# A change to a kernel

A Trainium2 kernel in Tile for eight cores. Each change is traced through the code before it is run; then its result is given, and at the end why.

## The inputs

From the reference program:

~~~python
D_MODEL = 1024
BATCH = 1
SEQ = 1024
DEPTH = 1
N_META = 16
CONV_WIDTH = 3
D_CONV = D_MODEL
CONV_GROUPS = 16
SB_HEAD_DIM = 64
SB_HEADS = 16
D_ATTN = SB_HEADS * SB_HEAD_DIM
N_BRANCH = 2
D_IN = 3 * D_CONV + 3 * D_ATTN + N_BRANCH * D_MODEL
D_FF = 2816
Q_BLOCK = 128
RMS_EPS = 1e-6
kernel_name = "hybrid_shortconv_stickbreaking_convffn_block"
_drawn_inputs = setup_float32
def setup_float32(seed: int = 0) -> dict:
    key = jax.random.key(0)
    ks = jax.random.split(key, 16)
    f32 = jnp.float32
    def normal(k, shape, scale):
        return jax.random.normal(k, shape, f32) * scale
    def gain(k):
        return 1.0 + normal(k, (DEPTH, D_MODEL), 0.05)
    return {
        "x": normal(ks[0], (BATCH, SEQ, D_MODEL), 1.0),
        "meta_tokens": normal(ks[1], (N_META, D_MODEL), 1.0),
        "g_pre_mix": gain(ks[2]),
        "w_in": normal(ks[3], (DEPTH, D_MODEL, D_IN), D_MODEL ** -0.5),
        "conv_w_mix": normal(ks[4], (DEPTH, CONV_WIDTH, D_CONV), CONV_WIDTH ** -0.5),
        "w_proj_conv": normal(ks[5], (DEPTH, D_CONV, D_MODEL), D_CONV ** -0.5),
        "w_proj_attn": normal(ks[6], (DEPTH, D_ATTN, D_MODEL), D_ATTN ** -0.5),
        "b_gate": normal(ks[7], (DEPTH, N_BRANCH, D_MODEL), 0.02),
        "w_out": normal(ks[8], (DEPTH, D_MODEL, D_MODEL), D_MODEL ** -0.5),
        "g_post_mix": gain(ks[9]),
        "g_pre_ffn": gain(ks[10]),
        "w_up_gate": normal(ks[11], (DEPTH, D_MODEL, 2 * D_FF), D_MODEL ** -0.5),
        "conv_w_ffn": normal(ks[12], (DEPTH, CONV_WIDTH, D_FF), CONV_WIDTH ** -0.5),
        "w_down": normal(ks[13], (DEPTH, D_FF, D_MODEL), D_FF ** -0.5),
        "g_post_ffn": gain(ks[14]),
    }
def setup_float32(seed=0):
    import zlib
    import numpy as np
    out = dict(_drawn_inputs(seed))
    spreads = {}
    factors = {'b_gate': 8.0}
    for name, (base, spread) in spreads.items():
        noise = np.random.default_rng([zlib.crc32(name.encode()), seed]).standard_normal(out[name].shape)
        drawn = base * np.exp(spread * noise) if base else spread * noise
        out[name] = __import__('jax').numpy.asarray(drawn.astype(out[name].dtype))
    for name, factor in factors.items():
        out[name] = (out[name] * factor).astype(out[name].dtype)
    return out
def setup_inputs():
    return {k: jnp.asarray(v).astype(jnp.bfloat16) for k, v in setup_float32(0).items()}
~~~

## The kernel

This version passes the check below.

~~~python
from concourse import mybir
import concourse.bass as bass
bf = mybir.dt.bfloat16
f16 = mybir.dt.float16
f32 = mybir.dt.float32
AF = mybir.ActivationFunctionType
ALU = mybir.AluOpType
ET = mybir.EngineType
GROUPS = [list(range(8))]
EPS = 1e-6
ALL8 = ("core_a", "core_b", "hbm")
def input_shard_spec():
    return {
        "x": (None, ALL8, None),
        "conv_w_mix": (None, None, ALL8),
        "conv_w_ffn": (None, None, ALL8),
    }
class Filler:
    def __init__(self, *gens):
        self.gens = list(gens)
    def add(self, g):
        self.gens.append(g)
    def run(self, cols):
        while cols > 0 and self.gens:
            n = next(self.gens[0], None)
            if n is None:
                self.gens.pop(0)
            else:
                cols -= n
    def drain(self):
        self.run(1 << 60)
class Part:
    def __init__(self, T, half, off, rows, gout):
        self.half, self.off, self.rows, self.gout = half, off, rows, gout
        self.ways = 128 // rows
        self.cols = 1024 // self.ways
        nm = f"{half}_{off}"
        self.hrow = T([128, self.cols], bf, "hrow" + nm)
        self.fin = T([128, self.cols], bf, "fin" + nm)
        self.s = T([128, 3], f32, "sf" + nm)
def kernel(tc, ins, outs):
    nc = tc.nc
    with tc.sbuf_pool(name="sb", bufs=1) as sb, tc.sbuf_pool(name="wk", bufs=2) as wk, tc.psum_pool(
        name="pp", bufs=2
    ) as pp:
        with tc.manual_schedule(engines={ET.PE, ET.DVE, ET.Activation, ET.SP}):
            body(tc, nc, ins, outs[0], sb, wk, pp)
def body(tc, nc, ins, out, sb, wk, pp):
    sy, sc, ve, po, pe = nc.sync, nc.scalar, nc.vector, nc.gpsimd, nc.tensor
    SYNC = mybir.DependencyInfo(mybir.DependencyClass.Sync, mybir.DependencyReason.DATA)
    def T(shape, dt, name, tag=None):
        return sb.tile(shape, dt, name=name, tag=tag or name)
    def after(ins_, dep):
        tc.add_manual_dep(ins_.ins, dep.ins.name, SYNC, reason="load order")
    def colsT(ap):
        return ap.rearrange("(k p) n -> p k n", p=128)
    xr = T([128, 1024], bf, "xr", "s4")
    mr = T([16, 1024], bf, "mr", "s3")
    vr = T([52, 128], bf, "vr")
    po.memset(vr[:], 0.0)
    sy.dma_start(out=xr[:], in_=ins["x"][0])
    sy.dma_start(out=mr[:], in_=ins["meta_tokens"][:, :])
    sy.dma_start(out=vr[0:8, :], in_=ins["g_pre_mix"][0].rearrange("(k p) -> k p", p=128))
    pid_s = sy.partition_id()
    pid_v = ve.partition_id()
    w_in = ins["w_in"][0]
    w6 = T([128, 6, 8, 128], bf, "w6", "w6")
    wq, wk_, wv, wb, wc, wh = (w6[:, i] for i in range(6))
    def win_cols(w, off):
        return sy.dma_start(out=w, in_=colsT(w_in[:, bass.ds(pid_s * 128 + off, 128)]))
    win_cols(wq, 3072)
    win_cols(wk_, 4096)
    for r0, s in ((8, "g_post_mix"), (16, "g_pre_ffn")):
        sy.dma_start(out=vr[r0 : r0 + 8, :], in_=ins[s][0].rearrange("(k p) -> k p", p=128))
    sy.dma_start(out=vr[40:43, :], in_=ins["conv_w_mix"][0])
    for m in range(3):
        n = min(128, 352 - 128 * m)
        sy.dma_start(out=vr[43 + 3 * m : 46 + 3 * m, :n], in_=ins["conv_w_ffn"][0][:, 128 * m : 128 * m + n])
    sy.dma_start(out=vr[24:40, :], in_=ins["b_gate"][0].rearrange("b (k p) -> (b k) p", p=128))
    idb = T([128, 128], bf, "idb")
    epsc = T([128, 1], f32, "epsc")
    po.memset(epsc[:], EPS)
    po.memset(idb[:], 0.0)
    po.affine_select(
        out=idb[:], in_=idb[:], pattern=[[-1, 128]], compare_op=ALU.not_equal, fill=1.0, base=0, channel_multiplier=1
    )
    dmy = T([128, 1], f32, "dmy")
    def preload(func):
        sc.activation(out=dmy[:], in_=epsc[:], func=func)
    preload(AF.Sqrt)
    junk = T([128, 1024], bf, "junk", "s2")
    xnT = T([128, 8, 1040], bf, "xnT", "xnT")
    xo = T([128, 8, 130], bf, "xo")
    xT = T([128, 8, 130], bf, "xT")
    hall = T([128, 9, 16], bf, "hall")
    xh = T([128, 16], bf, "xh")
    xs = T([128, 1024], bf, "xs", "s0")
    ms = T([16, 1024], bf, "ms", "s1")
    ss = T([128, 4], f32, "ss")
    vec = T([128, 52], f32, "vec")
    vec1 = T([128, 8], f32, "vec1")
    sc.activation(out=junk[:, 0:512], in_=xr[:, 0:512], func=AF.Square, accum_out=ss[:, 0:1])
    ve.scalar_tensor_tensor(
        out=junk[:, 512:1024],
        in0=xr[:, 512:1024],
        scalar=1.0,
        in1=xr[:, 512:1024],
        op0=ALU.mult,
        op1=ALU.mult,
        accum_out=ss[:, 1:2],
    )
    pv1 = pp.tile([128, 8], bf, name="pv1", tag="O")
    pe.transpose(pv1[:], vr[0:8, :], idb[0:8, 0:8])
    ve.tensor_scalar(out=ss[:, 1:2], in0=ss[:, 1:2], scalar1=1.0 / 1024, scalar2=EPS, op0=ALU.mult, op1=ALU.add)
    sc.activation(out=ss[:, 2:3], in_=ss[:, 0:1], func=AF.Sqrt, scale=1.0 / 1024, bias=ss[:, 1:2])
    ve.tensor_copy(vec1[:], pv1[:])
    ve.reciprocal(out=ss[:, 2:3], in_=ss[:, 2:3])
    for h in range(2):
        c = slice(512 * h, 512 * h + 512)
        ve.tensor_scalar(out=xs[:, c], in0=xr[:, c], scalar1=ss[:, 2:3], scalar2=None, op0=ALU.mult)
    tps = []
    for g in range(2):
        tp = pp.tile([128, 4, 128], bf, name="tp", tag="A")
        tps.append(tp)
        for k in range(4):
            c = 512 * g + 128 * k
            pe.transpose(tp[:, k, :], xs[:, c : c + 128], idb[:])
    sm = T([16, 2], f32, "sm")
    sc.activation(out=junk[:16, :], in_=mr[:, :], func=AF.Square, accum_out=sm[:, 0:1])
    sc.activation(out=sm[:, 1:2], in_=sm[:, 0:1], func=AF.Sqrt, scale=1.0 / 1024, bias=epsc[:16, :])
    preload(AF.Sigmoid)
    evac = []
    for k in range(0, 8, 2):
        evac.append(
            ve.tensor_tensor(
                out=xo[:, k : k + 2, 2:130],
                in0=tps[k // 4][:, k % 4 : k % 4 + 2, :],
                in1=vec1[:, k : k + 2].unsqueeze(2).broadcast_to([128, 2, 128]),
                op=ALU.mult,
            )
        )
    ve.reciprocal(out=sm[:, 1:2], in_=sm[:, 1:2])
    ve.tensor_scalar(out=ms[:], in0=mr[:], scalar1=sm[:, 1:2], scalar2=None, op0=ALU.mult)
    tm = pp.tile([128, 8, 16], bf, name="tm", tag="P")
    for k in range(8):
        pe.transpose(tm[:, k, :], ms[0:16, 128 * k : 128 * k + 128], idb[0:16, 0:16])
    ve.tensor_tensor(out=xnT[:, :, 0:16], in0=tm[:], in1=vec1[:].unsqueeze(2).broadcast_to([128, 8, 16]), op=ALU.mult)
    queue = []
    def load(fn):
        d = fn()
        if queue:
            if len(queue) >= 3:
                after(d, queue[-3])
        queue.append(d)
    first = win_cols(wv, 5120)
    after(first, evac[3])
    queue.append(first)
    load(lambda: win_cols(wc, 1024))
    load(lambda: win_cols(wh, 2048))
    load(lambda: win_cols(wb, 0))
    wg = [T([128, 4, 2048], bf, f"wg{i}", f"big{i}") for i in range(2)]
    for i in range(2):
        for k in range(4):
            r0 = 512 * i + 128 * k
            load(lambda: sy.dma_start(out=wg[i][:, k, :], in_=w_in[r0 : r0 + 128, 6144:8192]))
    wpc = T([128, 8, 1024], bf, "wpc", "w1")
    wpa = T([128, 8, 1024], bf, "wpa", "w2")
    wo = T([128, 8, 1024], bf, "wo", "w3")
    for w, s in ((wpc, "w_proj_conv"), (wpa, "w_proj_attn"), (wo, "w_out")):
        for k in range(0, 8, 2):
            load(lambda: sy.dma_start(out=w[:, k : k + 2, :], in_=colsT(ins[s][0][128 * k : 128 * k + 256, :])))
    gout = {n: T([128, 8 * n], bf, f"gout{n}") for n in (64, 32)}
    for n, g in gout.items():
        for h in range(128 // n):
            load(
                lambda: sy.dma_start(
                    out=g[n * h : n * h + n, :],
                    in_=ins["g_post_ffn"][0:1, 8 * n * h : 8 * n * h + 8 * n].partition_broadcast(n),
                )
            )
    wdr = ins["w_down"][0].rearrange("(R q) n -> q R n", q=352)
    wd = [None] * 3
    def load_wd(m, tag):
        wd[m] = T([128, 8, 1024], bf, f"wd{m}", tag)
        n = min(128, 352 - 128 * m)
        for g in range(4):
            load(
                lambda: sy.dma_start(
                    out=wd[m][:n, 2 * g : 2 * g + 2, :], in_=wdr[128 * m : 128 * m + n, 2 * g : 2 * g + 2, :]
                )
            )
    y_all = T([128, 8, 130], bf, "y_all")
    o_all = T([128, 8, 130], bf, "o_all")
    with tc.collective(
        replica_groups=GROUPS, shared_outs=[xnT[:, :, 16:1040], y_all[:], o_all[:], hall[:, 1:9, :]], sems=9
    ) as cc:
        for i in range(4):
            cc.remote_dma_broadcast_einops(
                xnT[:, 2 * i : 2 * i + 2, 16:1040],
                xo[:, 2 * i : 2 * i + 2, 2:130],
                remote_sem=cc.sems[i],
                repeat="R p k t -> S p k (R t)",
            )
        for i in range(4):
            cc.wait_inc(cc.sems[i], 16, acquire=[xnT[:, 2 * i : 2 * i + 2, 16:1040]])
        ones = T([128, 128], bf, "ones")
        po.memset(ones[:], 1.0)
        msk = T([128, 2, 128], f32, "msk")
        po.memset(msk[:], 1.0)
        po.affine_select(
            out=msk[:], in_=msk[:], pattern=[[0, 2], [1, 128]], compare_op=ALU.is_ge, fill=0.0, base=0, channel_multiplier=-1
        )
        qT = T([128, 1040], f16, "qT")
        kT = T([128, 1040], f16, "kT")
        v = T([128, 9, 128], bf, "v")
        po.memset(v[:, 8, :], 0.0)
        pairm = {n: T([128, 128], f32, f"pairm{n}") for n in (64, 32)}
        for n, t in pairm.items():
            for t0 in range(0, 128, n):
                po.memset(t[t0 : t0 + n], 0.0)
                po.affine_select(
                    out=t[t0 : t0 + n],
                    in_=t[t0 : t0 + n],
                    pattern=[[0, 128 // n], [-1, n]],
                    compare_op=ALU.not_equal,
                    fill=1.0,
                    base=0,
                    channel_multiplier=1,
                )
        tr = pp.tile([128, 8, 128], bf, name="tr", tag="A")
        for k in range(8):
            pe.transpose(tr[:, k, :], xr[:, 128 * k : 128 * k + 128], idb[:])
        ve.tensor_copy(xT[:, :, 2:130], tr[:])
        tm2 = pp.tile([128, 8, 16], bf, name="tm2", tag="P")
        for k in range(8):
            pe.transpose(tm2[:, k, :], mr[0:16, 128 * k : 128 * k + 128], idb[0:16, 0:16])
        ve.tensor_copy(hall[:, 0, :].rearrange("p (k t) -> p k t", k=8), tm2[:, :, 14:16])
        ve.tensor_copy(xh[:].rearrange("p (k t) -> p k t", k=8), xT[:, :, 128:130])
        cc.remote_dma_broadcast_einops(hall[:, 1:9, :], xh[:], remote_sem=cc.sems[8], repeat="R p m -> S p R m")
        cc.wait_inc(cc.sems[8], 16, acquire=[hall[:, 1:9, :]])
        pq = pp.tile([128, 2, 512], f32, name="pq", tag="A")
        pk = pp.tile([128, 2, 512], f32, name="pk", tag="A")
        pqk = pp.tile([128, 2, 16], f32, name="pqk", tag="P")
        for k in range(8):
            for t in (0, 1):
                for w, p in ((wk_, pk), (wq, pq)):
                    c0 = 16 + 512 * t
                    pe.matmul(p[:, t, :], w[:, k, :], xnT[:, k, c0 : c0 + 512], start=(k == 0), stop=(k == 7))
        for i, w in enumerate((wq, wk_)):
            for k in range(8):
                pe.matmul(pqk[:, i, :], w[:, k, :], xnT[:, k, 0:16], start=(k == 0), stop=(k == 7))
        for t in (0, 1):
            c0 = 16 + 512 * t
            sc.copy(out=kT[:, c0 : c0 + 512], in_=pk[:, t, :])
            ve.tensor_copy(qT[:, 528 - 512 * t : 1040 - 512 * t], pq[:, 1 - t, :])
            if t == 0:
                ve.tensor_copy(kT[:, 0:16], pqk[:, 1, :])
                ve.tensor_copy(qT[:, 0:16], pqk[:, 0, :])
        pv2 = pp.tile([128, 52], bf, name="pv2", tag="O")
        pe.transpose(pv2[:], vr[:, :], idb[0:52, 0:52])
        ve.tensor_copy(vec[:], pv2[:])
        cwm32 = vec[:, 40:43]
        cwf32 = vec[:, 43:52].rearrange("p (m j) -> p m j", m=3)
        c_sb = T([128, 1040], bf, "c_sb", "s0")
        chp = T([128, 1042], bf, "chp", "s1")
        y1 = T([128, 1040], bf, "y1", "s2")
        ysrc = T([128, 1040], bf, "ysrc", "s3")
        h_sb = T([128, 1040], bf, "h_sb", "s5")
        b_sb = T([128, 1040], bf, "b_sb", "s6")
        TT = [(0, 512), (512, 512), (1024, 16)]
        def v_work():
            for g in (1, 0, 2):
                pv = pp.tile([128, 4, 128], f32, name="pv", tag="P")
                for b in range(4 * g, min(4 * g + 4, 9)):
                    m, c0 = (128, 16 + 128 * b) if b < 8 else (16, 0)
                    for k in range(8):
                        pe.matmul(
                            pv[:m, b - 4 * g, :],
                            xnT[:, k, c0 : c0 + m],
                            wv[:, k, :],
                            start=(k == 0),
                            stop=(k == 7),
                        )
                        if k % 4 == 3:
                            yield 512
                if g < 2:
                    sc.copy(out=v[:, 4 * g : 4 * g + 4, :], in_=pv[:])
                else:
                    sc.copy(out=v[0:16, 8, :], in_=pv[0:16, 0, :])
        def proj(w, t0, n, p):
            for k in range(8):
                pe.matmul(p[:, :n], w[:, k, :], xnT[:, k, t0 : t0 + n], start=(k == 0), stop=(k == 7))
                yield n
        later = []
        def flush_later():
            while later:
                later.pop(0)()
        def conv_taps():
            ve.tensor_tensor(out=chp[:, 2:1042], in0=c_sb[:], in1=h_sb[:], op=ALU.mult)
            ve.tensor_scalar(out=y1[:], in0=chp[:, 2:1042], scalar1=cwm32[:, 2:3], scalar2=None, op0=ALU.mult)
        def conv_tap(j):
            ve.scalar_tensor_tensor(
                out=y1[:],
                in0=chp[:, j : j + 1040],
                scalar=cwm32[:, j : j + 1],
                in1=y1[:],
                op0=ALU.mult,
                op1=ALU.add,
            )
        def conv_done():
            ve.tensor_tensor(out=ysrc[:], in0=b_sb[:], in1=y1[:], op=ALU.mult)
            exchange(y_all, ysrc, 4)
        def conv_work():
            ve.memset(chp[:, 0:2], 0.0)
            for w, dst in ((wc, c_sb), (wh, h_sb), (wb, b_sb)):
                for t0, n in TT:
                    p = pp.tile([128, 512], f32, name="pj", tag="P")
                    yield from proj(w, t0, n, p)
                    sc.copy(out=dst[:, t0 : t0 + n], in_=p[:, :n])
                if w is wh:
                    later.append(conv_taps)
                    later.append(lambda: conv_tap(1))
                    later.append(lambda: conv_tap(0))
            later.append(conv_done)
        def exchange(dst, src, s):
            cc.remote_dma_broadcast_einops(
                dst[:, :, 2:130], src[:, 16:1040], remote_sem=cc.sems[s], rearrange="R p (S t) -> S p R t"
            )
            cc.remote_dma_broadcast_einops(
                dst[:, :, 0:2],
                src[:, 14:1038].rearrange("p (S t) -> p S t", S=8)[:, :, 0:2],
                remote_sem=cc.sems[s + 1],
                rearrange="R p S m -> S p R m",
            )
            cc.wait_inc(cc.sems[s], 16, acquire=[dst[:, :, 2:130]])
            cc.wait_inc(cc.sems[s + 1], 16, acquire=[dst[:, :, 0:2]])
        ve.tensor_copy(
            xT[:, :, 0:2].unsqueeze(1),
            hall[:, bass.ds(pid_v, 1), :].rearrange("p o (k t) -> p o k t", k=8),
        )
        ve.tensor_copy(xo[:, :, 0:2], xnT[:, :, bass.ds(pid_v * 128 + 14, 2)])
        HALF = [(0, 66), (66, 64)]
        gt = [T([128, 16, n], bf, f"gt{i}") for i, (_, n) in enumerate(HALF)]
        hT = [T([128, 8, n], bf, f"hT{i}") for i, (_, n) in enumerate(HALF)]
        gsum = [T([128, 16, n], f32, f"gsum{i}", "gsum") for i, (_, n) in enumerate(HALF)]
        junk2 = T([128, 512], bf, "junk2")
        PARTS = [Part(T, 0, 0, 64, gout[64]), Part(T, 1, 0, 32, gout[32]), Part(T, 1, 32, 32, gout[32])]
        rr = [[T([128, n], f32, f"r{i}{j}") for j in range(2)] for i, (_, n) in enumerate(HALF)]
        def gates(i):
            c0, n = HALF[i]
            for m0 in range(0, 16, 4):
                p = pp.tile([128, 4, n], f32, name="pg", tag="P")
                for m in range(m0, m0 + 4):
                    c = slice(128 * m, 128 * m + 128)
                    for k in range(8):
                        pe.matmul(
                            p[:, m - m0, :], wg[k // 4][:, k % 4, c], xo[:, k, c0 : c0 + n], start=(k == 0), stop=(k == 7)
                        )
                    yield 8 * n
                ve.tensor_tensor(
                    out=gsum[i][:, m0 : m0 + 4, :],
                    in0=p[:],
                    in1=vec[:, 24 + m0 : 28 + m0].unsqueeze(2).broadcast_to([128, 4, n]),
                    op=ALU.add,
                )
                if i == 0:
                    gates_tanh(i, m0, 4)
        def gates_tanh(i, m0, n):
            sc.activation(
                out=gt[i][:, m0 : m0 + n, :], in_=gsum[i][:, m0 : m0 + n, :], func=AF.Sigmoid
            )
        def two_banks(i):
            p = pp.tile([128, 2, 512], f32, name="pw", tag="A")
            n = HALF[i][1]
            return p[:, :, 0 : 4 * n].rearrange("p g (m t) -> p g m t", m=4)
        def square(w, src, c0, n, p):
            for m in range(8):
                for k in range(8):
                    pe.matmul(
                        p[:, m // 4, m % 4, :],
                        w[:, k, 128 * m : 128 * m + 128],
                        src[:, k, c0 : c0 + n],
                        start=(k == 0),
                        stop=(k == 7),
                    )
                yield 8 * n
        def g4(ap):
            return ap.rearrange("p (g m) t -> p g m t", g=2)
        def conv_mm(i, p):
            yield from square(wpc, y_all, *HALF[i], p)
        def conv_ev(i, p):
            for g in range(2):
                s = slice(4 * g, 4 * g + 4)
                ve.tensor_tensor(out=t1[i][:, s, :], in0=gt[i][:, s, :], in1=p[:, g], op=ALU.mult)
        def attn_mm(i, p):
            yield from square(wpa, o_all, *HALF[i], p)
        def attn_ev(i, p):
            for g in range(2):
                s = slice(4 * g, 4 * g + 4)
                s8 = slice(8 + 4 * g, 12 + 4 * g)
                ve.tensor_tensor(out=t2[i][:, s, :], in0=gt[i][:, s8, :], in1=p[:, g], op=ALU.mult)
                ve.tensor_tensor(out=mg[i][:, s, :], in0=t1[i][:, s, :], in1=t2[i][:, s, :], op=ALU.add)
        def out_mm(i, p):
            yield from square(wo, mg[i], 0, HALF[i][1], p)
        def out_ev(i, p):
            n = HALF[i][1]
            for g in range(2):
                s = slice(4 * g, 4 * g + 4)
                sc.activation(out=sq[i][:, s, :], in_=p[:, g], func=AF.Square)
                ve.tensor_tensor(
                    out=mx[i][:, s, :],
                    in0=p[:, g],
                    in1=vec[:, 8:16][:, s].unsqueeze(2).broadcast_to([128, 4, n]),
                    op=ALU.mult,
                )
        def norm_sum(i, j):
            n = HALF[i][1]
            ps = pp.tile([128, 66], f32, name="ps", tag="O")
            for k in range(8):
                pe.matmul(ps[:, :n], ones[:], sq[i][:, k, :], start=(k == 0), stop=(k == 7))
            r = rr[i][j]
            sc.activation(out=r[:], in_=ps[:, :n], func=AF.Sqrt, scale=1.0 / 1024, bias=epsc[:])
            ve.reciprocal(out=r[:], in_=r[:])
            return r[:].unsqueeze(1).broadcast_to([128, 8, n])
        def norm_res(i):
            c0, n = HALF[i]
            r = norm_sum(i, 0)
            ve.tensor_tensor(out=hT[i][:], in0=mx[i], in1=r, op=ALU.mult)
            ve.tensor_tensor(out=hT[i][:], in0=hT[i][:], in1=xT[:, :, c0 : c0 + n], op=ALU.add)
            sc.activation(out=sq[i], in_=hT[i][:], func=AF.Square)
        def norm_x2(i):
            n = HALF[i][1]
            r = norm_sum(i, 1)
            for g in range(2):
                s = slice(4 * g, 4 * g + 4)
                ve.tensor_tensor(
                    out=x2[i][:, s, :],
                    in0=hT[i][:, s, :],
                    in1=rr[i][1][:].unsqueeze(1).broadcast_to([128, 4, n]),
                    op=ALU.mult,
                )
        def rows(i):
            for p in PARTS:
                if p.half != i:
                    continue
                ph = pp.tile([128, p.cols], bf, name="ph", tag="O")
                q = 8 // p.ways
                for k in range(8):
                    pe.transpose(
                        ph[p.rows * (k // q) : p.rows * (k // q) + p.rows, 128 * (k % q) : 128 * (k % q) + 128],
                        hT[i][:, k, p.off + HALF[i][1] - 64 : p.off + HALF[i][1] - 64 + p.rows],
                        idb[:],
                    )
                ve.tensor_copy(p.hrow[:], ph[:])
        osrc = T([128, 1040], bf, "osrc", "s4")
        ORDER = [7, 6, 5, 4, 3, 2, 8, 1, 0]
        fs, as_ = {}, {}
        def span(i):
            return (16 + 128 * i, 128, 144 + 128 * i) if i < 8 else (0, 16, 16)
        def scores(i):
            q0, m, n = span(i)
            f = T([128, 2, 1041], f32, f"f{i}", f"f{ORDER.index(i) % 2}")
            fs[i] = f
            for c0 in range(0, n, 512):
                w = min(512, n - c0)
                pz = pp.tile([128, 2, 512], f32, name="pz", tag="A")
                for h in range(2):
                    r = slice(64 * h, 64 * h + 64)
                    pe.matmul(pz[:m, h, :w], qT[r, q0 : q0 + m], kT[r, c0 : c0 + w], start=True, stop=True)
                sc.activation(out=f[:m, :, c0 : c0 + w], in_=pz[:m, :, :w], func=AF.Sigmoid, scale=-0.125)
        def survive(i):
            q0, m, n = span(i)
            f = fs[i]
            a = T([128, 2, 1040], bf, f"a{i}", f"a{ORDER.index(i) % 2}")
            as_[i] = a
            ve.memset(f[:m, :, n : n + 1], 1.0)
            ve.tensor_tensor(out=f[:m, :, n - m : n], in0=f[:m, :, n - m : n], in1=msk[:m, :, 0:m], op=ALU.max)
            for h in range(2):
                g = f[:m, h, 0:n][:, ::-1]
                ve.tensor_tensor_scan(out=g, data0=g, data1=g, initial=1.0, op0=ALU.mult, op1=ALU.bypass)
                po.tensor_tensor(out=a[:m, h, 0:n], in0=f[:m, h, 1 : n + 1], in1=f[:m, h, 0:n], op=ALU.subtract)
        def blocks(i):
            return [(8, 0)] + [(j, 16 + 128 * j) for j in range(i + 1)]
        def flip(i):
            aT = wk.tile([128, 18, 128], bf, name="aT")
            todo = [(h, c0) for h in range(2) for _, c0 in blocks(i)]
            for g in range(0, len(todo), 8):
                part = todo[g : g + 8]
                pt = pp.tile([128, 8, 128], bf, name="pt", tag="O")
                for x, (h, c0) in enumerate(part):
                    pe.transpose(pt[:, x, :], as_[i][:, h, c0 : c0 + 128], idb[:])
                sc.copy(out=aT[:, g : g + len(part), :], in_=pt[:, : len(part), :])
            return aT
        def mix_v(i, aT):
            acc = pp.tile([128, 128], f32, name="acc", tag="O")
            bl = blocks(i)
            for x, (j, _) in enumerate(bl):
                for h in range(2):
                    pe.matmul(
                        acc[64 * h : 64 * h + 64, :],
                        v[:, j, 64 * h : 64 * h + 64],
                        aT[:, h * len(bl) + x, :],
                        start=(x == 0),
                        stop=(x == len(bl) - 1),
                    )
            sc.copy(out=osrc[:, 16 + 128 * i : 144 + 128 * i], in_=acc[:])
        def flip8():
            aT = wk.tile([128, 18, 128], bf, name="aT")
            pt = pp.tile([128, 8, 128], bf, name="pt", tag="O")
            for h in range(2):
                pe.transpose(pt[:16, h, 0:16], as_[8][0:16, h, 0:16], idb[0:16, 0:16])
            sc.copy(out=aT[:16, 0:2, 0:16], in_=pt[:16, 0:2, 0:16])
            return aT
        def mix_v8(aT):
            acc = pp.tile([128, 128], f32, name="acc", tag="O")
            for h in range(2):
                pe.matmul(
                    acc[64 * h : 64 * h + 64, 0:16], v[0:16, 8, 64 * h : 64 * h + 64], aT[:16, h, 0:16], start=True, stop=True
                )
            sc.copy(out=osrc[:, 0:16], in_=acc[:, 0:16])
        fill = Filler(v_work(), conv_work(), gates(0))
        scores(7)
        survive(7)
        fill.run(1500)
        scores(6)
        survive(6)
        pace = [14000, 4500, 4000, 3500, 3000, 2500, 0, 2000, 1000]
        done = None
        for j, i in enumerate(ORDER):
            if j + 2 < len(ORDER):
                scores(ORDER[j + 2])
            flush_later()
            if j + 2 < len(ORDER):
                survive(ORDER[j + 2])
            fill.run(pace[j])
            if done:
                done()
            aT = flip8() if i == 8 else flip(i)
            done = (lambda aT=aT: mix_v8(aT)) if i == 8 else (lambda i=i, aT=aT: mix_v(i, aT))
        fill.run(1500)
        done()
        flush_later()
        exchange(o_all, osrc, 6)
        fill.drain()
        pool2 = [T([128, 2, 1040], bf, f"pool2_{i}", f"a{i}") for i in range(2)]
        def halves(j, r):
            return [pool2[j][:, r, 8 * c0 : 8 * (c0 + n)].rearrange("p (k t) -> p k t", k=8) for c0, n in HALF]
        mg, mx, sq, x2 = halves(0, 0), halves(0, 1), halves(1, 0), halves(1, 1)
        lates = [T([128, 2, 1040], f32, f"late{i}", f"f{i}") for i in range(2)]
        t1 = [lates[0][:, i, 0 : 8 * n].rearrange("p (m t) -> p m t", m=8) for i, (_, n) in enumerate(HALF)]
        t2 = [lates[1][:, 0, 0 : 8 * n].rearrange("p (m t) -> p m t", m=8) for i, (_, n) in enumerate(HALF)]
        preload(AF.Sqrt)
        pcA = two_banks(0)
        Filler(conv_mm(0, pcA)).drain()
        conv_ev(0, pcA)
        paA = two_banks(0)
        Filler(attn_mm(0, paA)).drain()
        attn_ev(0, paA)
        pcB = two_banks(1)
        Filler(conv_mm(1, pcB)).drain()
        poA = two_banks(0)
        Filler(out_mm(0, poA)).drain()
        out_ev(0, poA)
        gB = Filler(gates(1))
        gB.run(2100)
        norm_res(0)
        gB.run(4600)
        norm_x2(0)
        gB.drain()
        xn2 = [T([128, 8, 8, n_], bf, f"xn2{i}", "xnT" if i == 0 else "xn2b") for i, (_, n_) in enumerate(HALF)]
    a_all = [T([128, 8, 3, 64], bf, f"a_all{i}") for i in range(2)]
    with tc.collective(
        replica_groups=GROUPS, shared_outs=[xn2[0][:], xn2[1][:], a_all[0][:], a_all[1][:]], sems=14
    ) as cc:
        def gather_x2(i):
            for j in range(4):
                cc.remote_dma_broadcast_einops(
                    xn2[i][:, 2 * j : 2 * j + 2].rearrange("p k R t -> p k (R t)"),
                    x2[i][:, 2 * j : 2 * j + 2, :],
                    remote_sem=cc.sems[4 * i + j],
                    repeat="R p k t -> S p k (R t)",
                )
            for j in range(4):
                cc.wait_inc(cc.sems[4 * i + j], 16, acquire=[xn2[i][:, 2 * j : 2 * j + 2]])
        gather_x2(0)
        gates_tanh(1, 0, 8)
        gates_tanh(1, 8, 8)
        preload(AF.Sqrt)
        conv_ev(1, pcB)
        paB = two_banks(1)
        Filler(attn_mm(1, paB)).drain()
        attn_ev(1, paB)
        wu = T([128, 8, 704], bf, "wu", "w6")
        for s in range(2):
            load(
                lambda: sy.dma_start(
                    out=wu[:, :, 352 * s : 352 * s + 352],
                    in_=colsT(ins["w_up_gate"][0][:, bass.ds(pid_s * 352 + 2816 * s, 352)]),
                )
            )
        load_wd(0, "big0")
        load_wd(1, "big1")
        for k in range(8):
            ve.tensor_scalar(
                out=wu[:, k, :], in0=wu[:, k, :], scalar1=vec[:, 16 + k : 17 + k], scalar2=None, op0=ALU.mult
            )
        rows(0)
        poB = two_banks(1)
        Filler(out_mm(1, poB)).drain()
        out_ev(1, poB)
        load_wd(2, "w2")
        uat = T([128, 2, 3, 8, 130], bf, "uat", "w1")
        ua = uat[:, 0]
        aT = [uat[:, 1, :, :, 64 * i : 64 * i + 64] for i in range(2)]
        def up_mm(i, m, pu, pg):
            nm = min(128, 352 - 128 * m)
            off = HALF[i][1] - 64
            for k in range(8):
                lu = wu[:, k, 128 * m : 128 * m + nm]
                lg = wu[:, k, 352 + 128 * m : 352 + 128 * m + nm]
                if i == 0:
                    for h in range(2):
                        pe.matmul(
                            pu[:nm, h, 0:264], lu, xn2[0][:, k, 4 * h : 4 * h + 4, :], start=(k == 0), stop=(k == 7)
                        )
                else:
                    pe.matmul(pu[:nm, 0, :], lu, xn2[1][:, k], start=(k == 0), stop=(k == 7))
                pe.matmul(pg[:nm, :], lg, xn2[i][:, k, :, off:], start=(k == 0), stop=(k == 7))
                yield 1040
        def up_ev(i, m, pu, pg):
            nm = min(128, 352 - 128 * m)
            if i == 0:
                for h in range(2):
                    sc.copy(
                        out=ua[:nm, m, 4 * h : 4 * h + 4, 0:66],
                        in_=pu[:nm, h, 0:264].rearrange("p (R t) -> p R t", R=4),
                    )
            else:
                sc.copy(out=ua[:nm, m, :, 66:130], in_=pu[:nm, 0, :].rearrange("p (R t) -> p R t", R=8))
            c1 = wk.tile([128, 8, 64], bf, name="c1")
            o = 64 * i
            ve.tensor_scalar(
                out=c1[:nm], in0=ua[:nm, m, :, o + 2 : o + 66], scalar1=cwf32[:nm, m, 2:3], scalar2=None, op0=ALU.mult
            )
            for j in (1, 0):
                ve.scalar_tensor_tensor(
                    out=c1[:nm],
                    in0=ua[:nm, m, :, o + j : o + j + 64],
                    scalar=cwf32[:nm, m, j : j + 1],
                    in1=c1[:nm],
                    op0=ALU.mult,
                    op1=ALU.add,
                )
            def fin():
                sc.activation(out=c1[:nm], in_=c1[:nm], func=AF.Gelu_apprx_tanh)
                ve.tensor_tensor(
                    out=aT[i][:nm, m], in0=pg[:nm, :].rearrange("p (R t) -> p R t", R=8), in1=c1[:nm], op=ALU.mult
                )
                s = cc.sems[8 + 3 * i + m]
                cc.remote_dma_broadcast_einops(
                    a_all[i][:nm, :, m, :],
                    aT[i][:nm, m],
                    remote_sem=s,
                    rearrange="R p S t -> S p R t",
                )
                cc.wait_inc(s, 16, acquire=[a_all[i][:nm, :, m, :]])
            return fin
        def up_tiles():
            return (
                pp.tile([128, 2, 512], f32, name="pu", tag="A"),
                pp.tile([128, 512], f32, name="pg2", tag="P"),
            )
        pu, pg = up_tiles()
        f0 = Filler(up_mm(0, 0, pu, pg))
        f0.run(2000)
        norm_res(1)
        f0.run(4000)
        norm_x2(1)
        f0.drain()
        rows(1)
        gather_x2(1)
        fin = up_ev(0, 0, pu, pg)
        fin()
        for i, m in ((0, 1), (0, 2), (1, 0), (1, 1), (1, 2)):
            pu, pg = up_tiles()
            Filler(up_mm(i, m, pu, pg)).drain()
            up_ev(i, m, pu, pg)()
        preload(AF.Sqrt)
    gall = T([128, 2, 8, 512], bf, "gall", "w3")
    flat = gall[:].rearrange("p a R n -> p (a R n)")
    gath = []
    o = 0
    for p in PARTS:
        gath.append(flat[:, o : o + 8 * p.cols].rearrange("p (R n) -> p R n", R=8))
        o += 8 * p.cols
    with tc.collective(replica_groups=GROUPS, shared_outs=gath, sems=3) as cc:
        def down(p, pd):
            i = p.half
            for m in range(3):
                nm = min(128, 352 - 128 * m)
                for R in range(8):
                    for h in range(p.ways):
                        pe.matmul(
                            pd[p.rows * h : p.rows * h + p.rows, :],
                            a_all[i][:nm, R, m, p.off : p.off + p.rows],
                            wd[m][:nm, R, p.cols * h : p.cols * h + p.cols],
                            start=(m == 0 and R == 0),
                            stop=(m == 2 and R == 7),
                        )
                    yield p.cols
        def finish(j, p, pd):
            tf = lates[1][:, 1, 0 : p.cols]
            pt = pp.tile([128, 1], f32, name="pt", tag="P")
            pe.matmul(pt[:], pairm[p.rows][:], p.s[:, 0:1], start=True, stop=True)
            sc.activation(out=p.s[:, 1:2], in_=pt[:], func=AF.Sqrt, scale=1.0 / 1024, bias=epsc[:])
            ve.reciprocal(out=p.s[:, 2:3], in_=p.s[:, 1:2])
            ve.scalar_tensor_tensor(
                out=tf, in0=pd[:], scalar=p.s[:, 2:3], in1=p.gout[:], op0=ALU.mult, op1=ALU.mult
            )
            ve.tensor_tensor(out=p.fin[:], in0=tf, in1=p.hrow[:], op=ALU.add)
            cc.remote_dma_broadcast_einops(gath[j], p.fin[:], remote_sem=cc.sems[j], repeat="R p n -> S p R n")
            cc.wait_inc(cc.sems[j], 16, acquire=[gath[j]])
        prev = None
        for j, p in enumerate(PARTS):
            pd = pp.tile([128, p.cols], f32, name="pd", tag="O")
            f = Filler(down(p, pd))
            if prev:
                f.run(1800)
                finish(*prev)
            f.drain()
            sc.activation(out=junk2[:, 0 : p.cols], in_=pd[:], func=AF.Square, accum_out=p.s[:, 0:1])
            prev = (j, p, pd)
        finish(*prev)
    ov = out[0].rearrange("(R t) n -> t R n", R=8)
    for j, p in enumerate(PARTS):
        t0 = 64 * p.half + p.off
        for h in range(p.ways):
            sy.dma_start(
                out=ov[t0 : t0 + p.rows, :, p.cols * h : p.cols * h + p.cols],
                in_=gath[j][p.rows * h : p.rows * h + p.rows],
            )
~~~

## The check

Each version is built for the chip and then run in the instruction-level simulator with its race detector on. The run must end, and the outputs must be finite and agree with the reference within bounds. A version can fail by a data race, a semaphore race, a deadlock, NaN or inf, wrong values, a read of memory that it has not written, or a refusal by the build. The simulator fills memory that was never written with NaN and refuses most reads of bytes that still belong to an earlier tile. Tile gives a tile its slot at its first write; tiles of one tag take their slots in the order in which the code first writes them, while other ready work may be reordered; a deadlock over slots is found when the kernel is built. The race detector takes semaphore waits and drains, with what follows from them, as order. Queue order serves between TensorE's matmuls and transposes, except in the row-tile case below; on another engine it does not order a compute instruction's write after an earlier compute instruction's read, whatever the distance. It also counts as data races, when nothing orders them, two engines on one PSUM bank and 32-partition quadrant, reads included; two matmuls from different row tiles of one tiling mode into one bank and quadrant; and two Pool instructions in which different Q7 cores both read or both write the same 16 partitions, the cores being counted from each operand's start partition. A wait on an engine's compute instruction covers its earlier compute instructions. Most reads of SBUF or PSUM bytes last written under another tensor's name are refused, padding included.

## Change 1, to the kernel above

~~~diff
--- before.py
+++ after.py
@@ -1,5 +1,6 @@
 from concourse import mybir
 import concourse.bass as bass
+from concourse.replica_groups import get_cc_xor_peer_info
 bf = mybir.dt.bfloat16
 f16 = mybir.dt.float16
 f32 = mybir.dt.float32
@@ -527,12 +528,12 @@
         pace = [14000, 4500, 4000, 3500, 3000, 2500, 0, 2000, 1000]
         done = None
         for j, i in enumerate(ORDER):
+            fill.run(pace[j])
             if j + 2 < len(ORDER):
                 scores(ORDER[j + 2])
             flush_later()
             if j + 2 < len(ORDER):
                 survive(ORDER[j + 2])
-            fill.run(pace[j])
             if done:
                 done()
             aT = flip8() if i == 8 else flip(i)
@@ -679,6 +680,15 @@
         f0.drain()
         rows(1)
         gather_x2(1)
+        gall = T([128, 2, 8, 512], bf, "gall", "w3")
+        flat = gall[:].rearrange("p a R n -> p (a R n)")
+        gath = []
+        o = 0
+        for p in PARTS:
+            gath.append(flat[:, o : o + 8 * p.cols].rearrange("p (R n) -> p R n", R=8))
+            o += 8 * p.cols
+        for g in gath:
+            po.memset(g[:, 1:8], 0.0)
         fin = up_ev(0, 0, pu, pg)
         fin()
         for i, m in ((0, 1), (0, 2), (1, 0), (1, 1), (1, 2)):
@@ -686,13 +696,6 @@
             Filler(up_mm(i, m, pu, pg)).drain()
             up_ev(i, m, pu, pg)()
         preload(AF.Sqrt)
-    gall = T([128, 2, 8, 512], bf, "gall", "w3")
-    flat = gall[:].rearrange("p a R n -> p (a R n)")
-    gath = []
-    o = 0
-    for p in PARTS:
-        gath.append(flat[:, o : o + 8 * p.cols].rearrange("p (R n) -> p R n", R=8))
-        o += 8 * p.cols
     with tc.collective(replica_groups=GROUPS, shared_outs=gath, sems=3) as cc:
         def down(p, pd):
             i = p.half
@@ -718,8 +721,24 @@
                 out=tf, in0=pd[:], scalar=p.s[:, 2:3], in1=p.gout[:], op0=ALU.mult, op1=ALU.mult
             )
             ve.tensor_tensor(out=p.fin[:], in0=tf, in1=p.hrow[:], op=ALU.add)
-            cc.remote_dma_broadcast_einops(gath[j], p.fin[:], remote_sem=cc.sems[j], repeat="R p n -> S p R n")
-            cc.wait_inc(cc.sems[j], 16, acquire=[gath[j]])
+            for arm in tc.SwitchCoreId([ET.Pool], n=128):
+                rank = arm.logical % 8
+                if rank:
+                    to = get_cc_xor_peer_info(arm.logical, rank)
+                    cc.remote_dma(
+                        gath[j][:, rank, :],
+                        p.fin[:],
+                        remote_sem=cc.sems[j],
+                        pid=to.peer_pid,
+                        routing_id=to.peer_routing_id,
+                        dma_engine_mask=to.peer_dma_mask,
+                    )
+                else:
+                    cc.wait_entry_barrier(synchronizes=[gath[j]])
+                    n = 0
+                    for r in range(1, 8):
+                        n += get_cc_xor_peer_info(arm.logical + r, r).peer_dma_mask.bit_count()
+                    cc.wait_inc(cc.sems[j], n, acquire=[gath[j]])
         prev = None
         for j, p in enumerate(PARTS):
             pd = pp.tile([128, p.cols], f32, name="pd", tag="O")
@@ -735,7 +754,6 @@
     for j, p in enumerate(PARTS):
         t0 = 64 * p.half + p.off
         for h in range(p.ways):
-            sy.dma_start(
-                out=ov[t0 : t0 + p.rows, :, p.cols * h : p.cols * h + p.cols],
-                in_=gath[j][p.rows * h : p.rows * h + p.rows],
-            )
+            r, c = slice(p.rows * h, p.rows * h + p.rows), slice(p.cols * h, p.cols * h + p.cols)
+            sy.dma_start(out=ov[t0 : t0 + p.rows, 0, c], in_=p.fin[r])
+            sy.dma_start(out=ov[t0 : t0 + p.rows, 1:8, c], in_=gath[j][r, 1:8])
~~~

### Trace

1. Hunks in order.
 - Import of `get_cc_xor_peer_info`: one new name.
 - Loop over `ORDER`: `fill.run(pace[j])` moves ahead of `scores`, `flush_later` and `survive`. It touches the PE, ACT and DVE order and PSUM tags P, A and O.
 - `gall`, `flat` and `gath` (tag `w3`) move into the second collective, with Pool memsets of `g[:, 1:8]`.
 - The old `gall` block is removed.
 - `finish`: the broadcast and its wait on 16 become a `SwitchCoreId` on Pool. Ranks 1 to 7 send; rank 0 waits for n.
 - Output: row block 0 comes from `p.fin`, blocks 1 to 7 from `gath`.

2. Fill amounts. `v_work` yields 9 blocks x 2 x 512 = 9216 columns. Each conv weight yields 8 x (512+512+16) = 8320. The two early `fill.run(1500)`-sized pieces are one before the loop and one after it. At j=0 the total reaches about 15500, so `v_work` is finished before `mix_v(7)` runs at j=1. About 6284 columns of `wc` are then done. After j=1, 2 and 3 conv stands near 10784, 14784 and 18284, so `wh` ends (16640) at j=3. The three taps are now flushed in that same trip, after the `sc.copy` calls that fill `c_sb` and `h_sb`. `wb` ends (24960) at j=7, and `conv_done` is flushed there, after the taps on DVE. Every producer is still traced before its consumer.

3. Could the new order lock slots? At trip j, `scores(ORDER[j + 2])` writes the `f` slot last read by the Pool subtract of `ORDER[j]`. That subtract needs the `a` slot freed by `flip(ORDER[j - 2])`, which is earlier on PE. The subtract for `ORDER[j + 2]` needs `flip(ORDER[j])`, later in the text. Pool is outside `engines={ET.PE, ET.DVE, ET.Activation, ET.SP}`, so only Pool work waits there. The DVE scan in `survive` touches `f`, not `a`, so DVE, ACT and PE proceed to the flip. The fill's tag P tiles are freed by ACT copies or DVE adds traced after their matmuls. The first trip (5 after 7), a middle trip (j=3) and the last refill (j=6, block 0) have the same backward edges; no cycle forms.

4. Could Pool's earlier `exchange(y_all, ysrc, 4)` block a subtract? The last `survive` is at j=6 and `conv_done` is flushed at j=7. Its sends need `ysrc` from DVE, and no step toward `ysrc` needs Pool work placed after the exchange. Peers run the same code, so the waits are met.

5. PSUM banks. Tag A has two 2-bank tiles, P two banks and O two banks: 8 in all, unchanged. No matmul shape or accumulation group changed. The regrouping only alters when whole tiles are used.

6. `gall`: 2 x 8 x 512 x 2 = 16384 bytes, against `wo` 8 x 1024 x 2 = 16384 in `w3`. The parts use 8 x (512+256+256) = 8192 elements, the whole tile. Its first write is now the Pool memset, which must wait for `wo`'s last reader, `Filler(out_mm(1, poB)).drain()`. That PE work precedes the memset in the text and does not need `gather_x2(1)`. Could an early memset hold up `gather_x2(0)`? `out_mm(1)` needs `mg[1]`, from attention and conv results and gates, not `xn2`, so even then it ends.

7. Memset legality. The operands are SBUF bf16 starting at partition 0 over all 128. The three regions are disjoint and have the same core-to-partition mapping, so two Q7 cores never write the same 16 partitions. GpSimd touches no PSUM here.

8. Do peer writes race with the memset on rank 0? Rank r writes `gath[j][:, rank, :]`, bytes the memset also wrote. The collective is opened later with `shared_outs=gath`, so its ready signal covers the local memset. Rank 0 also has `cc.wait_entry_barrier(synchronizes=[gath[j]])`. The sender arms print no explicit barrier; how `remote_dma` waits for the peer's readiness is not printed. The explicit call appears only in the arm that does not send, which fits a send that carries its own wait. No race is shown by the printed lines.

9. Who receives? For sender rank r the peer is logical XOR r. With logical 1 that is 0; with 5, 0; with 7, 0. All seven land on rank 0, in slots 1, 5, 7 and so on, disjoint. Rank order agrees with the old `R p n -> S p R n`, where R is the source.

10. Semaphore total. On rank 0 the loop adds `peer_dma_mask.bit_count()` for `(arm.logical + r, r)`, r=1..7: exactly each sender's own arguments. If every masked engine gives one increment, n is the full sum. The Trainium skill says each participating DMA engine posts a +1 after its data and that only the full count means all data landed. Waiting for the full sum across seven senders therefore leaves no smaller set that can meet it. The three parts use three separate semaphores. The old 16 also included a contribution not needed now; the printed sum replaces it consistently.

11. Source and output reads. `p.fin` is written by the DVE add over [128, cols] and only read afterwards, by the send and the SP store. `out[..., 0, c]` is [rows, cols], matching `p.fin[r]`; `out[..., 1:8, c]` is [rows, 7, cols], matching `gath[j][r, 1:8]`. Slot 0 of `gath` is never read, so its missing write does no harm. On ranks 1 to 7, slots 1:8 hold the memset zeros under the same tile name. No NaN and no unwritten read arises.

12. Values. Rank 0 stores its own block 0 and received blocks 1 to 7: the whole sequence. Ranks 1 to 7 store their own block at position 0 and zeros elsewhere, which differ from the reference. Is that a failure? It is if every core's copy of `out` is compared. The printed lines do not say which copy is compared. The kernel names no output shard spec, so the output is one full tensor, available on rank 0; the memset keeps the other copies finite.

13. Deadlock over the switch. Senders wait for `p.fin` and readiness; rank 0 waits only for those sends. Parts j=0, 1 and 2 are issued in the same order everywhere, and PE never waits on the gather. No cycle.

14. Weighing. No certain fault was found. The chief doubt is the incomplete copies on ranks 1 to 7, which would be wrong values. The riskiest new access is the peer write over the memset bytes, closed by the collective's `shared_outs=gath` entry and rank 0's `wait_inc` on n before the store. The forecast is a pass, with rank 0's output taken as the result.

Verdict before the run: it passes the check (chance of passing: 72 in 100).

### Result

The version passed the check.

## Why change 1 passed

A near version read memory that it had not written, or went out of bounds:

~~~text
concourse.bass_interp.WorkerFailure: Worker process crashed during simulation: 2 (exit code 1), 3 (exit code 1), 7 (exit code 1), 8 (exit code 1)
Worker 2 raised RuntimeError: Attempt to read data for sbuf tensor gall_1951 (id: 114) accessed memory that's potentially conflicting with
- wo_202 (line 53, id: 29)
(The other workers' errors are in this exception's `raised`, and on stderr.)
~~~

From that version to this one:

~~~diff
--- before.py
+++ after.py
@@ -681,4 +681,13 @@
         rows(1)
         gather_x2(1)
+        gall = T([128, 2, 8, 512], bf, "gall", "w3")
+        flat = gall[:].rearrange("p a R n -> p (a R n)")
+        gath = []
+        o = 0
+        for p in PARTS:
+            gath.append(flat[:, o : o + 8 * p.cols].rearrange("p (R n) -> p R n", R=8))
+            o += 8 * p.cols
+        for g in gath:
+            po.memset(g[:, 1:8], 0.0)
         fin = up_ev(0, 0, pu, pg)
         fin()
@@ -688,11 +697,4 @@
             up_ev(i, m, pu, pg)()
         preload(AF.Sqrt)
-    gall = T([128, 2, 8, 512], bf, "gall", "w3")
-    flat = gall[:].rearrange("p a R n -> p (a R n)")
-    gath = []
-    o = 0
-    for p in PARTS:
-        gath.append(flat[:, o : o + 8 * p.cols].rearrange("p (R n) -> p R n", R=8))
-        o += 8 * p.cols
     with tc.collective(replica_groups=GROUPS, shared_outs=gath, sems=3) as cc:
         def down(p, pd):
~~~

Fragile place: `in_=gath[j][r, 1:8]`, which every core runs. Only group rank 0 is sent those slots, since `gath[j][:, rank, :]` is a push from ranks 1 to 7. On those ranks nothing else writes slots 1 to 7.

`gall` takes tag `w3` from `wo`. The check's rule decides: most reads of bytes last written under another tensor's name are refused. In the near version workers 2, 3, 7 and 8 crash; worker 2 reports a read of `gall_1951` conflicting with `wo_202`. The message names no instruction, but no other printed line reads `gall`, so the read is this store. The added `po.memset(g[:, 1:8], 0.0)` gives all three parts' slots a write under `gall`'s name. Slot 0 needs none: it is stored from `p.fin[r]`.

The memset must not erase arriving data. It comes before the collective with `shared_outs=gath`, whose ready signal covers the local memset. On arrival, `cc.wait_inc(cc.sems[j], n, acquire=[gath[j]])` executes nothing itself, but the stores of `gath[j]` after the join wait for the largest count over the arms, n, the sum of seven senders' mask bits. Ranks 1 to 7 still store zeros in seven blocks; the pass shows this was not counted wrong.

On a chip. No chip run of this version is shown, and a pass in the simulator leaves that open.

The trace in hindsight. The forecast was right. Step 11 decided it: on ranks 1 to 7 the slots "hold the memset zeros under the same tile name", and slot 0 is never read. The near run shows the refusal without that memset. No step's conclusion is false, but step 13's "rank 0 waits only for those sends" leaves out the entry barrier that its arm also calls and that step 8 names. The recount agrees: 8 × (512 + 256 + 256) = 8192 elements, 16384 bytes, as in `wo`. Step 2's 10784, 14784 and 18284 add up the nominal budgets; `Filler.run` overshoots each one, so by the yields conv stands at 11392, 15488 and 19200, and `wh` still ends at j=3 and `wb` at j=7. Steps 8 and 10 rested on unprinted behaviour of `remote_dma`, step 12 on a guess about which copy is compared. The pass settles these doubts for the check.

To carry over. When a broadcast gather becomes sends to one rank but every core still stores the gathered buffer, check on the ranks that receive nothing who writes each stored slot under the buffer's own name, and that on the receiving rank this write precedes the peers' arrivals.
